# Layer 1 input projection: window-key/value and gate projection of the first token tile moved ahead of the second tile, with its weight split, copies and semaphore turns reordered

A Trainium2 kernel in raw Bass, reviewed for correctness before it was run.

## The reference

~~~python
import jax, jax.numpy as jnp
from jax import lax
import numpy as np
D_MODEL = 1024
BATCH = 1
SEQ = 256
DEPTH = 2
HEAD_DIM = 64
D_MIX = D_MODEL
CONV_WIDTH = D_MIX // 2
N_CONV_GROUPS = CONV_WIDTH // HEAD_DIM
ATTN_WIDTH = D_MIX - CONV_WIDTH
N_Q_HEADS = ATTN_WIDTH // HEAD_DIM
N_KV_GROUPS = 2
Q_PER_KV = N_Q_HEADS // N_KV_GROUPS
KV_WIDTH = N_KV_GROUPS * HEAD_DIM
N_GATES = 3
CMP_LEN = 32
CMP_STRIDE = 16
CMP_HIDDEN = 256
SLC_LEN = 64
SLC_TOPK = 16
WINDOW = 512
Q_CHUNK = 32
ROPE_THETA = 500000.0
ROPE_DIM = HEAD_DIM // 4
CONV_K = 3
FFN_CONV_K = 3
D_FF = 2816
ALPHA = (2.0 * DEPTH) ** 0.25
BETA = (8.0 * DEPTH) ** -0.25
NEG = -1e30
BIG = 1e9
kernel_name = 'hymba_shortconv_nsa_convffn_deepnorm'
def _in_split_points():
    sizes = [CONV_WIDTH] * 3 + [ATTN_WIDTH] + [KV_WIDTH] * 6 + [N_Q_HEADS * N_GATES]
    return [int(v) for v in np.cumsum(sizes)[:-1]], int(sum(sizes))
def _layer_norm(x, g, b, eps=1e-5):
    x32 = x.astype(jnp.float32)
    mu = jnp.mean(x32, -1, keepdims=True)
    var = jnp.mean(jnp.square(x32 - mu), -1, keepdims=True)
    return ((x32 - mu) * lax.rsqrt(var + eps) * g + b).astype(x.dtype)
def _head_rmsnorm(y, g, eps=1e-6):
    B, T, W = y.shape
    y32 = y.astype(jnp.float32).reshape(B, T, W // HEAD_DIM, HEAD_DIM)
    y32 = y32 * lax.rsqrt(jnp.mean(jnp.square(y32), -1, keepdims=True) + eps)
    return (y32.reshape(B, T, W) * g).astype(y.dtype)
def _causal_dwconv(z, w):
    K = w.shape[0]
    T = z.shape[1]
    zp = jnp.pad(z, ((0, 0), (K - 1, 0), (0, 0)))
    return sum(zp[:, k:k + T] * w[k] for k in range(K))
def _rope_tables(T):
    half = ROPE_DIM // 2
    inv_freq = ROPE_THETA ** (-(np.arange(half, dtype=np.float32) * 2.0 / ROPE_DIM))
    ang = jnp.arange(T, dtype=jnp.float32)[:, None] * jnp.asarray(inv_freq, jnp.float32)[None]
    return jnp.cos(ang)[:, None, :], jnp.sin(ang)[:, None, :]
def _partial_rope(x, cos, sin):
    half = ROPE_DIM // 2
    x1, x2, xp = x[..., :half], x[..., half:ROPE_DIM], x[..., ROPE_DIM:]
    rot = jnp.concatenate([x1 * cos - x2 * sin, x2 * cos + x1 * sin], -1).astype(x.dtype)
    return jnp.concatenate([rot, xp], -1)
def _masked_softmax(s, mask):
    s32 = jnp.where(mask, s.astype(jnp.float32), NEG)
    return jnp.where(mask, jax.nn.softmax(s32, axis=-1), 0.0)
def _slc_aggregation(T):
    nc = T // CMP_STRIDE - CMP_LEN // CMP_STRIDE + 1
    ns = T // SLC_LEN
    sc = np.arange(nc)[:, None] * CMP_STRIDE
    ss = np.arange(ns)[None, :] * SLC_LEN
    ov = np.clip(np.minimum(sc + CMP_LEN, ss + SLC_LEN) - np.maximum(sc, ss), 0, None)
    return jnp.asarray(ov / CMP_LEN, dtype=jnp.float32)
def _compress(a, pe, w1, b1, w2, b2):
    B, G, T, dk = a.shape
    r = CMP_LEN // CMP_STRIDE
    nsub = T // CMP_STRIDE
    nc = nsub - r + 1
    sub = a.reshape(B, G, nsub, CMP_STRIDE, dk)
    blocks = jnp.concatenate([sub[:, :, j:j + nc] for j in range(r)], axis=3)
    blocks = (blocks + pe).reshape(B, G, nc, CMP_LEN * dk)
    return jax.nn.gelu(blocks @ w1 + b1) @ w2 + b2
def _nsa(q, kc, vc, ks, vs, kw, vw, gates, pe, w1, b1, w2, b2):
    B, T, H, dk = q.shape
    G, R = N_KV_GROUPS, Q_PER_KV
    scale = dk ** -0.5
    qg = q.reshape(B, T, G, R, dk).transpose(0, 2, 3, 1, 4)
    to_g = lambda a: a.transpose(0, 2, 1, 3)
    k_cmp = _compress(to_g(kc), pe[0], w1[0], b1[0], w2[0], b2[0])
    v_cmp = _compress(to_g(vc), pe[1], w1[1], b1[1], w2[1], b2[1])
    nc = k_cmp.shape[2]
    cmp_end = jnp.arange(nc) * CMP_STRIDE + CMP_LEN - 1
    agg = _slc_aggregation(T)
    ns = T // SLC_LEN
    topk = min(SLC_TOPK, ns)
    kb_s = to_g(ks).reshape(B, G, ns, SLC_LEN, dk)
    vb_s = to_g(vs).reshape(B, G, ns, SLC_LEN, dk)
    pad = ((0, 0), (0, 0), (WINDOW, 0), (0, 0))
    kw_p = jnp.pad(to_g(kw), pad)
    vw_p = jnp.pad(to_g(vw), pad)
    blk = jnp.arange(ns)
    gather = jax.vmap(jax.vmap(lambda kb, ix: kb[ix]))
    def chunk(s):
        t = s + jnp.arange(Q_CHUNK)
        qc = lax.dynamic_slice_in_dim(qg, s, Q_CHUNK, axis=3) * scale
        sc = jnp.einsum('bgrqd,bgcd->bgrqc', qc, k_cmp)
        p_cmp = _masked_softmax(sc, cmp_end[None, :] <= t[:, None])
        o_cmp = jnp.einsum('bgrqc,bgcd->bgrqd', p_cmp, v_cmp)
        imp = jnp.einsum('bgrqc,cs->bgqs', p_cmp, agg)
        tb = t // SLC_LEN
        forced = (blk[None] == 0) | (blk[None] == tb[:, None]) | (blk[None] == tb[:, None] - 1)
        score = jnp.where(forced, BIG, imp)
        score = jnp.where(blk[None] <= tb[:, None], score, -BIG)
        _, idx = lax.top_k(score, topk)
        ks_sel = gather(kb_s, idx)
        vs_sel = gather(vb_s, idx).reshape(B, G, Q_CHUNK, topk * SLC_LEN, dk)
        ss = jnp.einsum('bgrqd,bgqnld->bgrqnl', qc, ks_sel).reshape(B, G, R, Q_CHUNK, topk * SLC_LEN)
        key_pos = idx[..., None] * SLC_LEN + jnp.arange(SLC_LEN)
        ms = (key_pos <= t[:, None, None]).reshape(B, G, 1, Q_CHUNK, topk * SLC_LEN)
        o_slc = jnp.einsum('bgrqm,bgqmd->bgrqd', _masked_softmax(ss, ms), vs_sel)
        kwin = lax.dynamic_slice_in_dim(kw_p, s, Q_CHUNK + WINDOW, axis=2)
        vwin = lax.dynamic_slice_in_dim(vw_p, s, Q_CHUNK + WINDOW, axis=2)
        wpos = s - WINDOW + jnp.arange(Q_CHUNK + WINDOW)
        mw = (wpos[None] <= t[:, None]) & (wpos[None] > t[:, None] - WINDOW) & (wpos[None] >= 0)
        sw = jnp.einsum('bgrqd,bgkd->bgrqk', qc, kwin)
        o_win = jnp.einsum('bgrqk,bgkd->bgrqd', _masked_softmax(sw, mw), vwin)
        return o_cmp, o_slc, o_win
    starts = jnp.arange(T // Q_CHUNK) * Q_CHUNK
    o_c, o_s, o_w = lax.map(chunk, starts)
    unchunk = lambda o: o.transpose(1, 0, 4, 2, 3, 5).reshape(B, T, H, dk)
    g = jax.nn.sigmoid(gates.astype(jnp.float32))
    out = g[..., 0:1] * unchunk(o_c) + g[..., 1:2] * unchunk(o_s) + g[..., 2:3] * unchunk(o_w)
    return out.astype(q.dtype).reshape(B, T, H * dk)
def setup_inputs(seed: int = 0) -> dict:
    key = jax.random.key(seed)
    ks = jax.random.split(key, 20)
    _, in_cols = _in_split_points()
    nrm = lambda k, shape, s: jax.random.normal(k, shape, jnp.float32) * s
    L = DEPTH
    return {
        'x': nrm(ks[0], (BATCH, SEQ, D_MODEL), 1.0),
        'w_in': nrm(ks[1], (L, D_MODEL, in_cols), D_MODEL ** -0.5),
        'short_conv_w': nrm(ks[2], (L, CONV_K, CONV_WIDTH), CONV_K ** -0.5),
        'cmp_pe': nrm(ks[3], (L, 2, CMP_LEN, HEAD_DIM), 0.02),
        'cmp_w1': nrm(ks[4], (L, 2, CMP_LEN * HEAD_DIM, CMP_HIDDEN), (CMP_LEN * HEAD_DIM) ** -0.5),
        'cmp_b1': nrm(ks[5], (L, 2, CMP_HIDDEN), 0.01),
        'cmp_w2': nrm(ks[6], (L, 2, CMP_HIDDEN, HEAD_DIM), CMP_HIDDEN ** -0.5),
        'cmp_b2': nrm(ks[7], (L, 2, HEAD_DIM), 0.01),
        'head_norm_g': 1.0 + nrm(ks[8], (L, D_MIX), 0.02),
        'w_out': nrm(ks[9], (L, D_MIX, D_MODEL), BETA * D_MIX ** -0.5),
        'ln1_g': 1.0 + nrm(ks[10], (L, D_MODEL), 0.02),
        'ln1_b': nrm(ks[11], (L, D_MODEL), 0.01),
        'w_up': nrm(ks[12], (L, D_MODEL, 2 * D_FF), D_MODEL ** -0.5),
        'ffn_conv_w': nrm(ks[13], (L, FFN_CONV_K, 2 * D_FF), FFN_CONV_K ** -0.5),
        'ffn_conv_b': nrm(ks[14], (L, 2 * D_FF), 0.01),
        'w_down': nrm(ks[15], (L, D_FF, D_MODEL), BETA * D_FF ** -0.5),
        'ln2_g': 1.0 + nrm(ks[16], (L, D_MODEL), 0.02),
        'ln2_b': nrm(ks[17], (L, D_MODEL), 0.01),
    }
def reference(x, w_in, short_conv_w, cmp_pe, cmp_w1, cmp_b1, cmp_w2, cmp_b2, head_norm_g,
              w_out, ln1_g, ln1_b, w_up, ffn_conv_w, ffn_conv_b, w_down, ln2_g, ln2_b):
    B, T, _ = x.shape
    split_points, _ = _in_split_points()
    cos, sin = _rope_tables(T)
    for i in range(DEPTH):
        proj = x @ w_in[i]
        (b_g, c_g, h, q, kc, vc, k_s, v_s, k_w, v_w, gates) = jnp.split(proj, split_points, axis=-1)
        conv_out = b_g * _causal_dwconv(c_g * h, short_conv_w[i])
        heads = lambda a, n: a.reshape(B, T, n, HEAD_DIM)
        q = _partial_rope(heads(q, N_Q_HEADS), cos, sin)
        kc = _partial_rope(heads(kc, N_KV_GROUPS), cos, sin)
        k_s = _partial_rope(heads(k_s, N_KV_GROUPS), cos, sin)
        k_w = _partial_rope(heads(k_w, N_KV_GROUPS), cos, sin)
        attn_out = _nsa(q, kc, heads(vc, N_KV_GROUPS), k_s, heads(v_s, N_KV_GROUPS), k_w,
                        heads(v_w, N_KV_GROUPS), gates.reshape(B, T, N_Q_HEADS, N_GATES),
                        cmp_pe[i], cmp_w1[i], cmp_b1[i], cmp_w2[i], cmp_b2[i])
        mixed = _head_rmsnorm(jnp.concatenate([conv_out, attn_out], -1), head_norm_g[i])
        x = _layer_norm(ALPHA * x + mixed @ w_out[i], ln1_g[i], ln1_b[i])
        u = _causal_dwconv(x @ w_up[i], ffn_conv_w[i]) + ffn_conv_b[i]
        val, gate = u[..., :D_FF], u[..., D_FF:]
        x = _layer_norm(ALPHA * x + (jax.nn.silu(gate) * val) @ w_down[i], ln2_g[i], ln2_b[i])
    return x
_drawn_inputs = setup_inputs
def setup_inputs(seed=0):
    import zlib
    import numpy as np
    out = dict(_drawn_inputs(seed))
    spreads = {}
    factors = {'cmp_pe': 6.867,
     'cmp_b1': 8.0,
     'cmp_b2': 7.064,
     'head_norm_g': 5.526,
     'ln1_b': 3.385,
     'ffn_conv_b': 8.0,
     'ln2_b': 3.494}
    for name, (base, spread) in spreads.items():
        noise = np.random.default_rng([zlib.crc32(name.encode()), seed]).standard_normal(out[name].shape)
        drawn = base * np.exp(spread * noise) if base else spread * noise
        out[name] = __import__('jax').numpy.asarray(drawn.astype(out[name].dtype))
    for name, factor in factors.items():
        out[name] = (out[name] * factor).astype(out[name].dtype)
    return out
~~~

## The kernel before

This version passed the check below.

Parts that the change does not touch are left out, as marked.

~~~python
from contextlib import ExitStack
import concourse.bass as bass
import numpy as np
from concourse import mybir
P = 128
D_MODEL, SEQ, DEPTH, HEAD = 1024, 256, 2, 64
KT = D_MODEL // P
TT = SEQ // P
CONV_W, ATTN_W, KV_W = 512, 512, 128
NH, NG = ATTN_W // HEAD, 2
NPAIR = NH // NG
ROPE = HEAD // 4
NBLK = SEQ // 16 - 1
NJ = 16
CMP_HID = 256
D_FF = 2816
STEPS = D_FF // (2 * P)
ALPHA = (2.0 * DEPTH) ** 0.25
SCALE = HEAD ** -0.5
MASKED = -1e30
Q0, KV0, KW0, G0COL = 3 * CONV_W, 3 * CONV_W + ATTN_W, 3 * CONV_W + ATTN_W + 4 * KV_W, 3 * CONV_W + ATTN_W + 6 * KV_W
NGATE = NH * 3
UNIT = 2048
RAWS, SLOTS = 3, 6
CONV_U = (5, 6, 9, 12, 13, 14)
W1_U = ((7, 8), (10, 11))
U_OUT, U_FFN = 15, 19
NU = U_FFN + 3 * STEPS
def raw_of(L, u):
    return (L * NU + u) % RAWS
def slot_of(L, u):
    return (L * NU + u) % SLOTS
N_ATT = 12
C_ID, C_CM, C_CC, C_SS = 0, 128, 256, 288
C_MA, C_M01, C_BM, C_BLK = 320, 350, 380, 388
C_ALL = C_BLK + 2
# ... lines 37 to 72 left out
ATT = att_units()
O_READY = [2, 4, 8, 12]
OUT_ORDER = (0, 1, 4, 5, 6, 7, 2, 3), tuple(range(8))
CREDIT = 1
FY_CREDIT = 4
H_CREDIT = 2
SUM_CREDIT = 4
JOINED = 3
def build(nc, x, w_in, short_conv_w, cmp_pe, cmp_w1, cmp_b1, cmp_w2, cmp_b2, head_norm_g, w_out, ln1_g, ln1_b,
          w_up, ffn_conv_w, ffn_conv_b, w_down, ln2_g, ln2_b, consts, out):
    fp32, f32r, bf16 = mybir.dt.float32, mybir.dt.float32r, mybir.dt.bfloat16
    ALU, ACT, AX = mybir.AluOpType, mybir.ActivationFunctionType, mybir.AxisListType
    with ExitStack() as ctx:
        def sb(name, shape, dt=fp32):
            return ctx.enter_context(nc.sbuf_tensor(name, shape, dt))
        def sem(name):
            return ctx.enter_context(nc.semaphore(name))
# ... lines 90 to 162 left out
        CMP_BANK, CONV_BANK, NORM_BANK, HEADS_BANK = 4, (4, 5, 4, 5, 5, 5), (3, 5), (4, 7)
        XT_BANK, MIX_BANK, X1T_BANK, ROWS_BANK, FFN_BANK = (4, 6), ((3, 4), (0, 1)), (4, 2), (6, 0), ((0, 1), (2, 3))
        JOINED_BANK = (6, 7, 4, 5)
        bank = [ctx.enter_context(nc.psum_tensor(f"bank{i}", [P, 512], fp32)) for i in range(8)]
# ... lines 167 to 177 left out
        par_T, par_ready, gates_in = sem("par_T"), sem("par_ready"), sem("gates_in")
        x_ready, xT_done, xT_hi, xT_lo = sem("x_ready"), sem("xT_done"), sem("xT_hi"), [sem("xT_lo0"), sem("xT_lo1")]
        x1_ready, x1T_done, x1T_hi, x1T_lo = sem("x1_ready"), sem("x1T_done"), sem("x1T_hi"), [sem("x1T_lo0"), sem("x1T_lo1")]
        proj_done, qkv_copied, rope_done = sem("proj_done"), sem("qkv_copied"), sem("rope_done")
        qkT_done, qkT_copied, qkT_hi = sem("qkT_done"), sem("qkT_copied"), sem("qkT_hi")
        blocks_in, blocks_hi, blocks_lo = sem("blocks_in"), sem("blocks_hi"), sem("blocks_lo")
# ... lines 184 to 201 left out
        silu_done, h_done, h_hi, h_lo = sem("silu_done"), sem("h_done"), sem("h_hi"), sem("h_lo")
        y2_done = sem("y2_done")
        passed = sem("passed")
        dve_seq, pool_seq = sem("dve_seq"), sem("pool_seq")
        def joined(s):
            return not isinstance(s, int) or s >= JOINED
        def up_source(s, odd, v, c):
            return up_y[:, 2 * v + c, :] if joined(s) else bank[4 + 2 * odd + v][:, SEQ * c:SEQ * (c + 1)]
        def sums_before(L, s):
            return 4 * (L * (STEPS - JOINED) + s - JOINED)
        def xT_turn(L, t, b):
            return 4 * L + (2 * t + b if L else t + 2 * b) + 1
        def out_unit_of(k):
            return U_OUT + (0, 3, 1, 2)[k // 2]
        def mix_turn(L, j, t=0):
            if j < 4:
                return 12 * L + (j + 1 if j < 2 else j + 5)
            return 12 * L + j + (5 if t else -1)
        def raw_round(L, u, i=0):
            return (L * NU + u) // RAWS + 2 * i
        def slot_round(L, u, i=0):
            return (L * NU + u) // SLOTS + i
        def unit_used(eng, L, u, i=0):
            eng.wait_ge(slot_free[slot_of(L, u)], CREDIT + slot_round(L, u, i) + 1)
        def split_hi(act, L, u, i=0):
            act.wait_ge(raw_in[raw_of(L, u)], 16 * (raw_round(L, u, i) + 1))
            act.wait_ge(slot_free[slot_of(L, u)], CREDIT + slot_round(L, u, i))
            nc.scalar.activation(ring_hi[slot_of(L, u)][:], raw[raw_of(L, u)][:], ACT.Copy).then_inc(hi_done, 1)
        def split_lo(eng, L, u, i=0):
            eng.wait_ge(hi_done, L * NU + u + 6 * i + 1)
            eng.tensor_tensor(ring_lo[slot_of(L, u)][:], raw[raw_of(L, u)][:], ring_hi[slot_of(L, u)][:].bitcast(fp32),
                              ALU.subtract).then_inc(split_done[raw_of(L, u)], 1)
        def kw_pieces(L):
            slot, src = slot_of(L, 4), raw[raw_of(L, 4)][:].rearrange("p (k n) -> p k n", k=KT)
            halves = [r[slot][:, 0:(KT - 1) * (256 + NGATE)].rearrange("p (k n) -> p k n", k=KT - 1) for r in (ring_hi, ring_lo)]
            return [([h[:, :, 0:256] for h in halves], src[:, 0:KT - 1, :]),
                    ([h[:, :, 256:] for h in halves], gate_w[:, 0:KT - 1, :]),
                    ([kw_last[:, a, 0:256] for a in range(2)], src[:, KT - 1, :]),
                    ([kw_last[:, a, 256:] for a in range(2)], gate_w[:, KT - 1, :])]
        def bcast(ap, axis, shape):
            return ap.unsqueeze(axis).to_broadcast(shape)
        def settled(eng):
            eng.sem_inc(passed, 1)
        block = ctx.enter_context(nc.Block())
        @block.sync
        def _(sp):
            def load(L, u, i, src, **view):
                dst = raw[raw_of(L, u)][:]
                if view:
                    dst = dst.rearrange(view.pop("to"), **view)
                sp.wait_ge(split_done[raw_of(L, u)], CREDIT + raw_round(L, u, i))
                settled(sp)
                sp.dma_start(dst, src).then_inc(raw_in[raw_of(L, u)], 16)
            def of(w, L):
                return w[bass.ds(L, 1)].rearrange("o a b -> (o a) b")
# ... lines 257 to 272 left out
            for L in range(DEPTH):
# ... lines 274 to 276 left out
                if L == 0:
                    for half, landed in enumerate((first_in, raw_in[0])):
                        src = of(w_in, 0)[2 * P * half:2 * P * (half + 1), Q0:Q0 + 512].rearrange("(k p) n -> p k n", p=P)
                        sp.dma_start(raw[0][:, 1024 * half:1024 * (half + 1)].rearrange("p (k n) -> p k n", k=2), src).then_inc(landed, 16)
                        load_x(half, 0)
                    load_x(0, 1)
# ... lines 283 to 288 left out
                sp.wait_ge(stage_free, CREDIT + L)
                sp.dma_start(gate_w[:], of(w_in, L)[:, G0COL:G0COL + NGATE].rearrange("(k p) n -> p k n", p=P)).then_inc(gate_in, 16)
                sp.dma_start(ffn_stage[:, 0:3, :], of(ffn_conv_w, L).rearrange("k (c p) -> c k p", p=P)).then_inc(par_in, 16)
                sp.dma_start(ffn_stage[:, 3, :], ffn_conv_b[bass.ds(L, 1)].rearrange("o (c p) -> (o c) p", p=P)).then_inc(par_in, 16)
# ... lines 293 to 319 left out
            for t in range(TT):
                for n in range(2):
                    sp.wait_ge(x_ready, 4 * DEPTH + 2 * t + n + 1)
                    cols = slice(512 * n, 512 * (n + 1))
                    sp.dma_start(out[0, P * t:P * (t + 1), cols], x_tok[:, t, cols]).then_inc(out_done, 16)
            sp.wait_ge(out_done, 16 * 2 * TT)
        @block.scalar
        def _(act):
# ... lines 328 to 331 left out
            def first_high(u, half):
                act.wait_ge(first_in if u + half == 0 else raw_in[u], 16)
                cols = slice(1024 * half, 1024 * (half + 1))
                nc.scalar.activation(ring_hi[u][:, cols], raw[u][:, cols], ACT.Copy).then_inc((first_hi[u], hi_done)[half], 1)
            def x_high(L, banks, t, done, hi, halves=(0, 1)):
                for b in halves:
                    act.wait_ge(done, xT_turn(L, t, b) if done is xT_done else 4 * L + 2 * t + b + 1)
                    nc.scalar.activation(xh[:, 4 * b:4 * b + 4, P * t:P * (t + 1)],
                                         bank[banks[t] + b][:].rearrange("p (k n) -> p k n", k=4),
                                         ACT.Copy).then_inc(hi, 1)
            def copy_q(L, t):
                if t == 0:
                    act.wait_ge(proj_done, 3 * L + 1)
                else:
                    unit_used(act, L, 1)
                nc.scalar.activation(qkv[:, t, 0:512].rearrange("p (i g d) -> p g i d", i=NPAIR, g=NG),
                                     bank[t][:].rearrange("p (g i d) -> p g i d", i=NPAIR, g=NG),
                                     ACT.Copy).then_inc(qkv_copied, 1)
            def kv_slots(t):
                return qkv[:, t, 512:1280].rearrange("p (b a f) -> p b a f", b=2, a=3)
            def copy_kv(L, t):
                if t == 0:
                    act.wait_ge(proj_done, 3 * L + 2)
                else:
                    unit_used(act, L, 3)
                for b in range(2):
                    ins = nc.scalar.activation(kv_slots(t)[:, b, 0:2, :],
                                               bank[2 + t][:].rearrange("p (a b f) -> p b a f", a=2, b=2)[:, b], ACT.Copy)
                ins.then_inc(qkv_copied, 1)
            def split_kw_hi(L):
                act.wait_ge(raw_in[raw_of(L, 4)], 16 * (raw_round(L, 4) + 1))
                act.wait_ge(slot_free[slot_of(L, 4)], CREDIT + slot_round(L, 4))
                act.wait_ge(gate_in, 16 * (L + 1))
                for (hi, _), src in kw_pieces(L):
                    ins = nc.scalar.activation(hi, src, ACT.Copy)
                ins.then_inc(hi_done, 1)
            def copy_kw(L, t):
                if t == 0:
                    act.wait_ge(proj_done, 3 * L + 3)
                else:
                    unit_used(act, L, 4)
                nc.scalar.activation(egate[:, t, :], bank[4 + t][:, 256:256 + NGATE], ACT.Exp, scale=-1.0).then_inc(gates_in, 1)
                nc.scalar.activation(kv_slots(t)[:, :, 2, :], bank[4 + t][:, 0:256].rearrange("p (b f) -> p b f", b=2),
                                     ACT.Copy).then_inc(qkv_copied, 1)
            def copy_c(L, pair):
                unit_used(act, L, CONV_U[3 * pair])
# ... lines 378 to 416 left out
            def copy_cmp(L):
                act.wait_ge(vc_done, 2 * L + 2)
                nc.scalar.activation(acc[:, 1, :], bank[CMP_BANK][:], ACT.Copy).then_inc(vc_copied, 1)
            def mix_high(j, dst, src):
                nc.scalar.activation(dst, src, ACT.Copy, scale=par[:, j:j + 1]).then_inc(mix_hi, 1)
            def mix_conv(L, pair):
                act.wait_ge(conv_norm, 2 * L + pair + 1)
# ... lines 424 to 440 left out
            def ffn_step(L, s, odd, value, gate, h_user, units, dst=None):
                G = L * STEPS + s
# ... lines 443 to 481 left out
            for L in range(DEPTH):
                if L == 0:
                    first_high(0, 0)
                    x_high(L, XT_BANK, 0, xT_done, xT_hi, (0,))
                    first_high(0, 1)
                    x_high(L, XT_BANK, 1, xT_done, xT_hi, (0,))
                    x_high(L, XT_BANK, 0, xT_done, xT_hi, (1,))
                    for half in range(2):
                        first_high(1, half)
                    x_high(L, XT_BANK, 1, xT_done, xT_hi, (1,))
                    for u in (2, 3):
                        split_hi(act, L, u)
                    split_kw_hi(L)
                else:
                    x_high(L, XT_BANK, 0, xT_done, xT_hi)
                    split_hi(act, L, 3)
                    split_kw_hi(L)
                    x_high(L, XT_BANK, 1, xT_done, xT_hi)
                copy_q(L, 0)
                split_hi(act, L, 5)
                copy_kv(L, 0)
                copy_q(L, 1)
                split_hi(act, L, 6)
                split_hi(act, L, 7)
                copy_kv(L, 1)
                act.wait_ge(par_T, L + 1)
                for v in range(2):
                    nc.scalar.activation(
                        ffn_par[:, :, v].rearrange("p s c k -> p k s c"),
                        bank[6][:, 0:176].rearrange("p (k v s c) -> p k v s c", k=4, v=2, c=2)[:, :, v], ACT.Copy)
                nc.scalar.activation(par[:], bank[6][:, 176:232], ACT.Copy).then_inc(par_ready, 1)
                split_hi(act, L, 8)
                copy_kw(L, 0)
                split_hi(act, L, 9)
                copy_kw(L, 1)
                split_hi(act, L, 10)
                copy_c(L, 0)
                for b, (dst, src) in enumerate(((qTh[:, 0:2, :], bank[6]), (qTh[:, 2:4, :], bank[7]), (kTh[:], bank[0]))):
                    act.wait_ge(qkT_done, 4 * L + b + 1)
                    nc.scalar.activation(dst.rearrange("p i n -> p (i n)"), src[:], ACT.Copy).then_inc(qkT_hi, 1)
                for kv in range(2):
                    act.wait_ge(blocks_in, 2 * L + kv + 1)
                    nc.scalar.activation(blocks_h[kv], blocks[kv], ACT.Copy).then_inc(blocks_hi, 1)
                split_hi(act, L, 11)
                conv_init(L, 0)
# ... lines 527 to 532 left out
                for g in range(NG):
                    rows = slice(HEAD * g, HEAD * (g + 1))
                    ins = nc.scalar.activation(kcTh[rows, g, :], bank[2][rows, 384:384 + NBLK], ACT.Copy)
                ins.then_inc(kc_hi, 1)
# ... lines 537 to 647 left out
        def _(dve):
            V = nc.vector
# ... lines 650 to 652 left out
            V.memset(warm[:], 1.0).then_inc(warm_ready, 1)
            dve.sem_inc(x_ready, 4)
            def first_low(u, half):
                if half == 0:
                    dve.wait_ge(first_hi[u], 1)
                else:
                    dve.wait_ge(hi_done, u + 1)
                cols = slice(1024 * half, 1024 * (half + 1))
                V.tensor_tensor(ring_lo[u][:, cols], raw[u][:, cols], ring_hi[u][:, cols].bitcast(fp32),
                                ALU.subtract).then_inc((first_lo[u], split_done[u])[half], 1)
            def masks():
                dve.wait_ge(ident_in, 16)
                V.tensor_copy(ident_b[:], ident).then_inc(masks_ready, 1)
                dve.wait_ge(const_in, 16)
                V.tensor_copy(cmask_b[:], cst[:, C_CM:C_CM + P]).then_inc(masks_ready, 1)
                dve.wait_ge(const_ready, 4)
            def x_low(L, banks, t, hi, lo, halves=(0, 1)):
                for b in halves:
                    dve.wait_ge(hi, xT_turn(L, t, b) if hi is xT_hi else 4 * L + 2 * t + b + 1)
                    dst = slice(4 * b, 4 * b + 4), slice(P * t, P * (t + 1))
                    V.tensor_tensor(xl[:, dst[0], dst[1]], bank[banks[t] + b][:].rearrange("p (k n) -> p k n", k=4),
                                    xh[:, dst[0], dst[1]].bitcast(fp32), ALU.subtract).then_inc(lo, 1)
            def rope(L, t, chain):
                dve.wait_ge(qkv_copied, 6 * L + 5 + t)
                head = qkv[:, t, 0:14 * HEAD].rearrange("p (h d) -> p h d", d=HEAD)
                cc = bcast(cst[:, C_CC + 16 * t:C_CC + 16 * t + 16], 1, [P, 14, 16])
                ss = cst[:, C_SS + 16 * t:C_SS + 16 * t + 16]
                if t:
                    dve.wait_ge(rope_done, 2 * L + t)
                V.tensor_tensor(rope_a, head[:, :, 0:16], cc, ALU.mult)
                V.tensor_tensor(rope_b[:, :, 0:8], head[:, :, 8:16], bcast(ss[:, 0:8], 1, [P, 14, 8]), ALU.mult)
                chain.mark(V.tensor_tensor(rope_b[:, :, 8:16], head[:, :, 0:8], bcast(ss[:, 8:16], 1, [P, 14, 8]), ALU.mult))
                chain.wait()
                V.tensor_tensor(head[:, :, 0:16], rope_a, rope_b, ALU.add).then_inc(rope_done, 1)
            def conv_taps(L, pair, chain):
                dve.wait_ge(y_init, 2 * L + pair + 1)
# ... lines 689 to 773 left out
            def softmax_cmp(L, chain):
# ... lines 775 to 784 left out
                chain.wait()
                V.tensor_tensor(flat, flat, bcast(cmax[:], 2, [P, TT * NH, NBLK]), ALU.subtract).then_inc(cmax_done, 1)
            def scale_cmp(L, chain):
                sc = cprobs.rearrange("p (t h c) -> p t h c", t=TT, h=NH)
# ... lines 789 to 828 left out
            def normalise_conv(L, pair):
                dve.wait_ge(bc_done, 2 * L + pair + 1)
                half = conv_o[:, 2 * pair:2 * pair + 2, :].rearrange("p c n -> p (c n)")
                V.tensor_tensor(half, half, bank[NORM_BANK[pair]][:], ALU.mult).then_inc(conv_norm, 1)
            def mix_low(j, lo, hi, src):
                V.scalar_tensor_tensor(lo, src, par[:, j:j + 1], hi.bitcast(fp32), ALU.mult, ALU.subtract).then_inc(mix_lo, 1)
            def mix_conv_low(L, pair):
                for m in range(2):
# ... lines 837 to 871 left out
            def ffn_step(L, s, odd, value, gate, units, hi=None, lo=None):
                G = L * STEPS + s
# ... lines 874 to 895 left out
                for u in units[0:1]:
                    if u:
                        split_lo(V, *u)
                dve.wait_ge(silu_done, G + 1)
                y = ffn_y[:, odd].rearrange("p v c n -> p v (c n)")
                V.tensor_tensor(y[:, 0], y[:, 0], y[:, 1], ALU.mult).then_inc(h_done, 1)
                for u in units[1:2]:
                    if u:
                        split_lo(V, *u)
                dve.wait_ge(h_hi, G + 1)
                hi, lo = (hTh[:, odd], hTl[:, odd]) if hi is None else (hi, lo)
                V.tensor_tensor(lo.rearrange("p c n -> p (c n)"), y[:, 0], hi.rearrange("p c n -> p (c n)").bitcast(fp32),
                                ALU.subtract).then_inc(h_lo, 1)
                for u in units[2:3]:
                    if u:
                        split_lo(V, *u)
            chain = Chain(dve, dve_seq)
            for L in range(DEPTH):
                if L == 0:
                    first_low(0, 0)
                    x_low(L, XT_BANK, 0, xT_hi, xT_lo[0], (0,))
                    first_low(0, 1)
                    x_low(L, XT_BANK, 1, xT_hi, xT_lo[1], (0,))
                    x_low(L, XT_BANK, 0, xT_hi, xT_lo[0], (1,))
                    for half in range(2):
                        first_low(1, half)
                    x_low(L, XT_BANK, 1, xT_hi, xT_lo[1], (1,))
                    split_lo(V, L, 2)
                    split_lo(V, L, 3)
                    masks()
                else:
                    x_low(L, XT_BANK, 1, xT_hi, xT_lo[1])
                dve.wait_ge(hi_done, L * NU + 5)
                for (hi, lo), src in kw_pieces(L):
                    ins = V.tensor_tensor(lo, src, hi.bitcast(fp32), ALU.subtract)
                ins.then_inc(split_done[raw_of(L, 4)], 1)
                for u in (5, 6, 7, 8):
                    split_lo(V, L, u)
                dve.wait_ge(par_ready, L + 1)
                for t in range(TT):
                    rope(L, t, chain)
                split_lo(V, L, 9)
                for b, (dst, hi, src) in enumerate(((qTl[:, 0:2, :], qTh[:, 0:2, :], bank[6]), (qTl[:, 2:4, :], qTh[:, 2:4, :], bank[7]),
                                                    (kTl[:], kTh[:], bank[0]))):
                    dve.wait_ge(qkT_hi, 3 * L + b + 1)
                    V.tensor_tensor(dst.rearrange("p i n -> p (i n)"), src[:], hi.rearrange("p i n -> p (i n)").bitcast(fp32),
                                    ALU.subtract).then_inc(qkT_copied, 1)
                dve.wait_ge(qkT_done, 4 * L + 4)
                for kv in range(2):
                    tok = bank[1][:, 256 * kv:256 * (kv + 1)].rearrange("p (g c r) -> p r g c", g=NG, r=8)
                    for half in range(2):
                        pos = par[:, 24 + 16 * kv + 8 * half:32 + 16 * kv + 8 * half]
                        ins = V.tensor_tensor(blocks[kv][:, 8 * half:8 * half + 8, :].rearrange("p r (g c) -> p r g c", g=NG),
                                              tok[:, :, :, half:half + NBLK],
                                              pos.unsqueeze(2).unsqueeze(3).to_broadcast([P, 8, NG, NBLK]), ALU.add)
                    ins.then_inc(blocks_in, 1)
                for kv in range(2):
                    dve.wait_ge(blocks_hi, 2 * L + kv + 1)
                    V.tensor_tensor(blocks_l[kv], blocks[kv], blocks_h[kv].bitcast(fp32), ALU.subtract).then_inc(blocks_lo, 1)
                dve.wait_ge(gates_in, 2 * L + 2)
                gates = egate[:].rearrange("p t n -> p (t n)")
                chain.mark(V.tensor_scalar(gates, gates, 1.0, None, ALU.add))
                conv_gate(L, 0)
                maxima(L, 0, chain)
                split_lo(V, L, 10)
                maxima(L, 1, chain)
                hidden(L, 0, chain)
                split_lo(V, L, 11)
                conv_taps(L, 0, chain)
                conv_product(L, 0)
                dve.wait_ge(kc_hi, L + 1)
                for g in range(NG):
                    rows = slice(HEAD * g, HEAD * (g + 1))
                    ins = V.tensor_tensor(kcTl[rows, g, :], bank[2][rows, 384:384 + NBLK], kcTh[rows, g, :].bitcast(fp32), ALU.subtract)
                ins.then_inc(cmp_copied, 1)
# ... lines 971 to 1025 left out
                head_squares(L, 1)
                split_lo(V, L, 20)
                scale_heads(L, 1)
                residual(L, 0, 0, 0, MIX_BANK, chain)
# ... lines 1030 to 1041 left out
                for u in range(21, 25):
                    split_lo(V, L, u)
                ffn_step(L, 0, 0, (19, 0), (20, 0), [(L, 25), (L, 26)])
                ffn_step(L, 1, 1, (21, 0), (22, 0), [(L, 27), (L, 28)])
# ... lines 1046 to 1049 left out
                last = (STEPS - 5) // 2
                following = [(L + 1, u) for u in range(3)] if L + 1 < DEPTH else []
                ffn_step(L, STEPS - 2, 1, (26, last), (27, last), [(L, NU - 2), (L, NU - 1)] + following[0:1])
                ffn_step(L, STEPS - 1, 0, (29, last), (30, last), [None, None] + following[1:2], last_hTh, last_hTl)
                for n in range(2):
                    residual(L, 1, 0, n, FFN_BANK, chain)
                moments(L, 1, 0, chain)
                centre(L, 1, 0, chain)
                normalise(L, 1, 0, x_ready, chain)
                residual(L, 1, 1, 0, FFN_BANK, chain)
                if L + 1 < DEPTH:
                    x_low(L + 1, XT_BANK, 0, xT_hi, xT_lo[0])
                    split_lo(V, L + 1, 2)
                residual(L, 1, 1, 1, FFN_BANK, chain)
                moments(L, 1, 1, chain)
                centre(L, 1, 1, chain)
                if L + 1 < DEPTH:
                    split_lo(V, L + 1, 3)
                normalise(L, 1, 1, x_ready, chain)
        @block.tensor
        def _(pe):
            def mm3(dst, ah, al, bh, bl, start, stop, **kw):
                pe.matmul(dst, ah, bh, start=start, stop=False, **kw)
                pe.matmul(dst, ah, bl, start=False, stop=False, **kw)
                return pe.matmul(dst, al, bh, start=False, stop=stop, **kw)
            def wait_unit(L, u, i=0):
                pe.wait_ge(split_done[raw_of(L, u)], CREDIT + raw_round(L, u, i) + 1)
            def free_unit(ins, L, u):
                ins.then_inc(slot_free[slot_of(L, u)], 1)
            def w_view(L, u, k):
                return (ring_hi[slot_of(L, u)][:].rearrange("p (k n) -> p k n", k=k),
                        ring_lo[slot_of(L, u)][:].rearrange("p (k n) -> p k n", k=k))
            def transpose_x(L, ready, banks, t, done, halves=(0, 1)):
                for b in halves:
                    if L == 0 and ready is x_ready:
                        pe.wait_ge(x_in[t][b], 16)
                    else:
                        pe.wait_ge(ready, 4 * L + 2 * t + b + 1)
                    for k in range(4):
                        ins = pe.transpose(bank[banks[t] + b][:, P * k:P * (k + 1)],
                                           x_tok[:, t, P * (4 * b + k):P * (4 * b + k + 1)], ident)
                    ins.then_inc(done, 1)
            def conv_unit(L, idx, part, half=None):
                u = CONV_U[idx]
                if part == 0 and half in (None, 0):
                    wait_unit(L, u)
                    if idx < 2:
                        pe.wait_ge(qkv_copied, 6 * L + 5 + idx)
                    elif idx in (2, 4):
                        pe.wait_ge(c_copied, 2 * L + idx // 2)
                    else:
                        pe.wait_ge(z_done, 2 * L + idx // 2)
                wh, wl = w_view(L, u, KT)
                cols = slice(P * part, P * (part + 1))
                for k in range(KT) if half is None else range(4 * half, 4 * half + 4):
                    ins = mm3(bank[CONV_BANK[idx]][:, SEQ * part:SEQ * (part + 1)], wh[:, k, cols], wl[:, k, cols],
                              xh[:, k, :], xl[:, k, :], k == 0, k == KT - 1)
                if part and half in (None, 1):
                    free_unit(ins, L, u)
            def scores_pair(L, n):
                br, t, _, heads, kb = ATT[n]
# ... lines 1111 to 1115 left out
                keys = P * kb
                tok = slice(P * t, P * (t + 1))
                for j, h in enumerate(heads):
                    for a, (q, k) in enumerate(((qTh, kTh), (qTh, kTl), (qTl, kTh))):
                        for g in range(NG):
                            rows = slice(HEAD * g, HEAD * (g + 1))
                            pe.matmul(bank[g][:, keys * j:keys * (j + 1)], q[rows, h, tok], k[rows, br, 0:keys],
                                      start=j + a == 0, stop=False, skip_group_check=True)
                for g in range(NG):
# ... lines 1125 to 1272 left out
            def up(L, s, odd, value, gate):
# ... lines 1274 to 1294 left out
                G = L * STEPS + s
# ... lines 1296 to 1312 left out
            def down(L, s, odd, u):
                wait_unit(L, *u)
                pe.wait_ge(h_lo, H_CREDIT + L * STEPS + s + 1)
                for t in range(TT):
                    for c in range(2):
                        for n in range(2):
                            ins = down_product(L, s if isinstance(s, int) else None, odd, u[0], t, n, c)
                free_unit(ins, L, u[0])
            def down_last(L):
                first, mid, final = range(STEPS - 3, STEPS)
                def piece(s, t, n):
                    for c in range(2):
                        ins = down_product(L, s, s % 2, NU - STEPS + s, t, n, c)
                    return ins
                for s in (first, mid, final):
                    wait_unit(L, NU - STEPS + s)
                    pe.wait_ge(h_lo, H_CREDIT + L * STEPS + s + 1)
                    for n in range(2):
# ... lines 1331 to 1333 left out
                    if s == mid:
                        piece(first, 1, 0)
                piece(mid, 1, 0)
                piece(final, 1, 0).then_inc(y2_done, 1)
                free_unit(piece(first, 1, 1), L, NU - STEPS + first)
                free_unit(piece(mid, 1, 1), L, NU - STEPS + mid)
                if L + 1 < DEPTH:
                    transpose_x(L + 1, x_ready, XT_BANK, 0, xT_done, (0,))
                free_unit(piece(final, 1, 1), L, NU - STEPS + final)
                if L + 1 < DEPTH:
                    transpose_x(L + 1, x_ready, XT_BANK, 0, xT_done, (1,))
            def keep_busy(dst, count):
                for _ in range(count):
                    pe.matmul(dst[:], warm[:, 0:P], warm[:], start=True, stop=True)
            pe.wait_ge(warm_ready, 1)
            keep_busy(bank[7], 10)
            pe.wait_ge(ident_in, 16)
            pe.wait_ge(const_ready, 4)
            for L in range(DEPTH):
                if L == 0:
                    transpose_x(L, x_ready, XT_BANK, 0, xT_done, (0,))
                    keep_busy(bank[7], 6)
                in_order = [(t, first, b) for t in range(TT) for first in (0, 2) for b in range(2)] if L else \
                    [(t, first, b) for first in (0, 2) for b in range(2) for t in range(TT)]
                for t, first, b in in_order:
                    tok = slice(P * t, P * (t + 1))
                    u = first + b
                    if t == 0:
                        if L == 0 and u < 2:
                            pe.wait_ge(first_lo[u], 1)
                        else:
                            wait_unit(L, u)
                    if first == 0:
                        pe.wait_ge(xT_lo[t], 2 * L + b + 1)
                    wh, wl = w_view(L, u, 4)
                    for kk in range(4):
                        k = 4 * b + kk
                        if L + t == 0 and u < 2 and kk == 2:
                            if u == 0:
                                transpose_x(L, x_ready, XT_BANK, 1, xT_done, (0,))
                                transpose_x(L, x_ready, XT_BANK, 0, xT_done, (1,))
                            wait_unit(L, u)
                        ins = mm3(bank[first + t][:], xh[:, k, tok], xl[:, k, tok], wh[:, kk, :], wl[:, kk, :],
                                  k == 0, k == KT - 1)
                    if t:
                        free_unit(ins, L, u)
                    elif b:
                        ins.then_inc(proj_done, 1)
                    if L + t + u == 0:
                        transpose_x(L, x_ready, XT_BANK, 1, xT_done, (1,))
                    elif L and t == 0 and u == 2:
                        transpose_x(L, x_ready, XT_BANK, 1, xT_done)
                pe.wait_ge(par_in, 16 * 8 * (L + 1))
                settled(pe)
                nf = 4 * STEPS
                for k in range(4):
                    pe.transpose(bank[6][:, nf * k:nf * (k + 1)], ffn_stage[:, k, :], ident[0:nf, 0:nf])
                pe.transpose(bank[6][:, 4 * nf:4 * nf + 56], par_stage[:], ident[0:56, 0:56]).then_inc(par_T, 1)
                wait_unit(L, 4)
                wide = 256 + NGATE
                wh, wl = (r[slot_of(L, 4)][:, 0:(KT - 1) * wide].rearrange("p (k n) -> p k n", k=KT - 1) for r in (ring_hi, ring_lo))
                for t in range(TT):
                    tok = slice(P * t, P * (t + 1))
                    for k in range(KT):
                        hi, lo = (wh[:, k, :], wl[:, k, :]) if k < KT - 1 else (kw_last[:, 0, :], kw_last[:, 1, :])
                        ins = mm3(bank[4 + t][:, 0:wide], xh[:, k, tok], xl[:, k, tok], hi, lo, k == 0, k == KT - 1)
                    if t:
                        free_unit(ins, L, 4)
                    else:
                        ins.then_inc(proj_done, 1)
                for part in range(2):
                    conv_unit(L, 0, part)
                pe.wait_ge(par_ready, L + 1)
                for b in range(2):
                    for t in range(TT):
                        pe.wait_ge(rope_done, 2 * L + t + 1)
                        for m in range(2):
                            h = 2 * b + m
                            ins = pe.transpose(bank[6 + b][:, SEQ * m + P * t:SEQ * m + P * (t + 1)], qkv[:, t, P * h:P * (h + 1)], ident)
                    ins.then_inc(qkT_done, 1)
                for m in range(2):
                    for t in range(TT):
# ... lines 1416 to 1532 left out
_INS = ['x', 'w_in', 'short_conv_w', 'cmp_pe', 'cmp_w1', 'cmp_b1', 'cmp_w2', 'cmp_b2', 'head_norm_g', 'w_out', 'ln1_g',
        'ln1_b', 'w_up', 'ffn_conv_w', 'ffn_conv_b', 'w_down', 'ln2_g', 'ln2_b']
def kernel(**inputs):
# ... lines 1536 to 1539 left out
    for name in _INS:
        a = np.ascontiguousarray(inputs[name])
        arrays[f"in_{name}"] = a
        args.append(nc.dram_tensor(f"in_{name}", a.shape, mybir.dt.from_np(a.dtype), kind="ExternalInput").ap())
    arrays["in_consts"] = shape_constants()
    args.append(nc.dram_tensor("in_consts", (P, C_ALL), mybir.dt.float32, kind="ExternalInput").ap())
    args.append(nc.dram_tensor("out_0", (1, SEQ, D_MODEL), mybir.dt.float32, kind="ExternalOutput").ap())
# ... lines 1547 to 1549 left out
~~~

## The change

At the boundary between the layers, TensorE waits for the second token tile of x to be normalised before it can transpose and project it. The change fills that wait in layer 1 by projecting the window keys, values and gates of token tile 0 first, with the transposes of tile 1 placed inside that projection. The low half of unit 4 is therefore split earlier on VectorE, before the last residual of layer 0, and ScalarE copies the result out right after `copy_kv(L, 0)`. `kw_turn` gives the new `qkv_copied` counts, and layer 0 keeps its order.

~~~diff
--- before.py
+++ after.py
@@ -210,8 +210,10 @@
         def sums_before(L, s):
             return 4 * (L * (STEPS - JOINED) + s - JOINED)
         def xT_turn(L, t, b):
             return 4 * L + (2 * t + b if L else t + 2 * b) + 1
+        def kw_turn(L, t):
+            return 6 * L + (3 + 3 * t if L else 5 + t)
         def out_unit_of(k):
             return U_OUT + (0, 3, 1, 2)[k // 2]
         def mix_turn(L, j, t=0):
             if j < 4:
@@ -499,8 +501,10 @@
                     x_high(L, XT_BANK, 1, xT_done, xT_hi)
                 copy_q(L, 0)
                 split_hi(act, L, 5)
                 copy_kv(L, 0)
+                if L:
+                    copy_kw(L, 0)
                 copy_q(L, 1)
                 split_hi(act, L, 6)
                 split_hi(act, L, 7)
                 copy_kv(L, 1)
@@ -510,9 +514,10 @@
                         ffn_par[:, :, v].rearrange("p s c k -> p k s c"),
                         bank[6][:, 0:176].rearrange("p (k v s c) -> p k v s c", k=4, v=2, c=2)[:, :, v], ACT.Copy)
                 nc.scalar.activation(par[:], bank[6][:, 176:232], ACT.Copy).then_inc(par_ready, 1)
                 split_hi(act, L, 8)
-                copy_kw(L, 0)
+                if L == 0:
+                    copy_kw(L, 0)
                 split_hi(act, L, 9)
                 copy_kw(L, 1)
                 split_hi(act, L, 10)
                 copy_c(L, 0)
@@ -672,9 +677,9 @@
                     dst = slice(4 * b, 4 * b + 4), slice(P * t, P * (t + 1))
                     V.tensor_tensor(xl[:, dst[0], dst[1]], bank[banks[t] + b][:].rearrange("p (k n) -> p k n", k=4),
                                     xh[:, dst[0], dst[1]].bitcast(fp32), ALU.subtract).then_inc(lo, 1)
             def rope(L, t, chain):
-                dve.wait_ge(qkv_copied, 6 * L + 5 + t)
+                dve.wait_ge(qkv_copied, kw_turn(L, t))
                 head = qkv[:, t, 0:14 * HEAD].rearrange("p (h d) -> p h d", d=HEAD)
                 cc = bcast(cst[:, C_CC + 16 * t:C_CC + 16 * t + 16], 1, [P, 14, 16])
                 ss = cst[:, C_SS + 16 * t:C_SS + 16 * t + 16]
                 if t:
@@ -908,8 +913,13 @@
                                 ALU.subtract).then_inc(h_lo, 1)
                 for u in units[2:3]:
                     if u:
                         split_lo(V, *u)
+            def split_kw_lo(L):
+                dve.wait_ge(hi_done, L * NU + 5)
+                for (hi, lo), src in kw_pieces(L):
+                    ins = V.tensor_tensor(lo, src, hi.bitcast(fp32), ALU.subtract)
+                ins.then_inc(split_done[raw_of(L, 4)], 1)
             chain = Chain(dve, dve_seq)
             for L in range(DEPTH):
                 if L == 0:
                     first_low(0, 0)
@@ -922,14 +932,11 @@
                     x_low(L, XT_BANK, 1, xT_hi, xT_lo[1], (1,))
                     split_lo(V, L, 2)
                     split_lo(V, L, 3)
                     masks()
+                    split_kw_lo(L)
                 else:
                     x_low(L, XT_BANK, 1, xT_hi, xT_lo[1])
-                dve.wait_ge(hi_done, L * NU + 5)
-                for (hi, lo), src in kw_pieces(L):
-                    ins = V.tensor_tensor(lo, src, hi.bitcast(fp32), ALU.subtract)
-                ins.then_inc(split_done[raw_of(L, 4)], 1)
                 for u in (5, 6, 7, 8):
                     split_lo(V, L, u)
                 dve.wait_ge(par_ready, L + 1)
                 for t in range(TT):
@@ -1059,13 +1066,13 @@
                 residual(L, 1, 1, 0, FFN_BANK, chain)
                 if L + 1 < DEPTH:
                     x_low(L + 1, XT_BANK, 0, xT_hi, xT_lo[0])
                     split_lo(V, L + 1, 2)
+                    split_lo(V, L + 1, 3)
+                    split_kw_lo(L + 1)
                 residual(L, 1, 1, 1, FFN_BANK, chain)
                 moments(L, 1, 1, chain)
                 centre(L, 1, 1, chain)
-                if L + 1 < DEPTH:
-                    split_lo(V, L + 1, 3)
                 normalise(L, 1, 1, x_ready, chain)
         @block.tensor
         def _(pe):
             def mm3(dst, ah, al, bh, bl, start, stop, **kw):
@@ -1093,9 +1100,9 @@
                 u = CONV_U[idx]
                 if part == 0 and half in (None, 0):
                     wait_unit(L, u)
                     if idx < 2:
-                        pe.wait_ge(qkv_copied, 6 * L + 5 + idx)
+                        pe.wait_ge(qkv_copied, kw_turn(L, idx))
                     elif idx in (2, 4):
                         pe.wait_ge(c_copied, 2 * L + idx // 2)
                     else:
                         pe.wait_ge(z_done, 2 * L + idx // 2)
@@ -1352,12 +1359,29 @@
             for L in range(DEPTH):
                 if L == 0:
                     transpose_x(L, x_ready, XT_BANK, 0, xT_done, (0,))
                     keep_busy(bank[7], 6)
+                wide = 256 + NGATE
+                kw_hi, kw_lo = (r[slot_of(L, 4)][:, 0:(KT - 1) * wide].rearrange("p (k n) -> p k n", k=KT - 1) for r in (ring_hi, ring_lo))
+                def project_kw(t):
+                    if t == 0:
+                        wait_unit(L, 4)
+                    tok = slice(P * t, P * (t + 1))
+                    for k in range(KT):
+                        if L and t == 0 and k == KT - 3:
+                            transpose_x(L, x_ready, XT_BANK, 1, xT_done)
+                        hi, lo = (kw_hi[:, k, :], kw_lo[:, k, :]) if k < KT - 1 else (kw_last[:, 0, :], kw_last[:, 1, :])
+                        ins = mm3(bank[4 + t][:, 0:wide], xh[:, k, tok], xl[:, k, tok], hi, lo, k == 0, k == KT - 1)
+                    if t:
+                        free_unit(ins, L, 4)
+                    else:
+                        ins.then_inc(proj_done, 1)
                 in_order = [(t, first, b) for t in range(TT) for first in (0, 2) for b in range(2)] if L else \
                     [(t, first, b) for first in (0, 2) for b in range(2) for t in range(TT)]
                 for t, first, b in in_order:
                     tok = slice(P * t, P * (t + 1))
+                    if L and t and first + b == 0:
+                        project_kw(0)
                     u = first + b
                     if t == 0:
                         if L == 0 and u < 2:
                             pe.wait_ge(first_lo[u], 1)
@@ -1380,28 +1404,16 @@
                     elif b:
                         ins.then_inc(proj_done, 1)
                     if L + t + u == 0:
                         transpose_x(L, x_ready, XT_BANK, 1, xT_done, (1,))
-                    elif L and t == 0 and u == 2:
-                        transpose_x(L, x_ready, XT_BANK, 1, xT_done)
                 pe.wait_ge(par_in, 16 * 8 * (L + 1))
                 settled(pe)
                 nf = 4 * STEPS
                 for k in range(4):
                     pe.transpose(bank[6][:, nf * k:nf * (k + 1)], ffn_stage[:, k, :], ident[0:nf, 0:nf])
                 pe.transpose(bank[6][:, 4 * nf:4 * nf + 56], par_stage[:], ident[0:56, 0:56]).then_inc(par_T, 1)
-                wait_unit(L, 4)
-                wide = 256 + NGATE
-                wh, wl = (r[slot_of(L, 4)][:, 0:(KT - 1) * wide].rearrange("p (k n) -> p k n", k=KT - 1) for r in (ring_hi, ring_lo))
-                for t in range(TT):
-                    tok = slice(P * t, P * (t + 1))
-                    for k in range(KT):
-                        hi, lo = (wh[:, k, :], wl[:, k, :]) if k < KT - 1 else (kw_last[:, 0, :], kw_last[:, 1, :])
-                        ins = mm3(bank[4 + t][:, 0:wide], xh[:, k, tok], xl[:, k, tok], hi, lo, k == 0, k == KT - 1)
-                    if t:
-                        free_unit(ins, L, 4)
-                    else:
-                        ins.then_inc(proj_done, 1)
+                for t in range(L and 1, TT):
+                    project_kw(t)
                 for part in range(2):
                     conv_unit(L, 0, part)
                 pe.wait_ge(par_ready, L + 1)
                 for b in range(2):
~~~

## The check

The check is the build for the chip, then a run in the instruction-level simulator with its race detector on. The run must end, and the outputs must be finite and agree with the reference within bounds. The ways it can end:

A. it passes
B. a data race: two accesses to the same memory (SBUF, PSUM or DRAM) that nothing orders, a PSUM bank conflict among them
C. a semaphore race: a wait that different increments can meet, or an increment or clear that is not ordered with a wait and can change what the wait sees
D. deadlock or hang: instructions wait on each other for ever, whether the build finds the cycle, the simulator stops, or the run times out
E. NaN or inf turns up in an output or on the way
F. wrong values: finite, but they differ from the reference by more than the check allows
G. a read of memory that was never written or still holds another tile's data, or an access out of bounds
H. the build refuses the kernel: no space, an operand or instruction that the hardware rules do not allow, or a check of the builder such as low-precision accumulation
I. the chip stops the program with an error

## The review, before the run

**Deadlock at the layer boundary (highest risk).** VectorE now stops in `split_kw_lo(L + 1)` before `residual(L, 1, 1, 1)`, waiting for `hi_done` at 52+5 = 57.
- ScalarE reaches that count after `x_high(1, t=0)`, `split_hi(1,3)` and `split_kw_hi(1)`.
- The old VectorE order already waited for `x_high(1, t=0)` at this point, so ScalarE's layer 0 work does not depend on the remaining tile 1 normalisation.
- Units 55 and 56 use slots 1 and 2, last held by units 49 and 50. `down_last` frees both before it waits on `x_ready`. Nine frees plus the credit give 10, the count waited for.
- Unit 56 uses raw 2. Its load waits for the split of unit 53, which is `following[1:2]` in the last `ffn_step`, earlier on VectorE.
- `gate_in` for layer 1 depends on SP lines partly not shown. The visible gate is `stage_free`, for staging buffers consumed early in layer 0.

**TensorE progress.**
- `project_kw(0)` waits for `split_done[2]` ≥ 1+18+1 = 20. Raw 2 has 19 splits up to unit 56, plus the credit.
- At k = 5 it waits for `x_ready` 7 and 8. VectorE produces these in `normalise(0,1,1)` with no need of the unfinished projection.
- ScalarE then meets `xT_done` 7 and 8 and continues. No cycle exists.

**`proj_done`.** Layer 1 still increments in the order q, kv, kw, giving 4, 5, 6. These match `3 * L + 1`, `+2` and `+3`.

**`qkv_copied`.**
- Layer 0 stays at kw = 5 and 6.
- Layer 1 goes q0 = 7, kv0 = 8, kw0 = 9, q1 = 10, kv1 = 11, kw1 = 12. `kw_turn(1, t)` is 9 and 12, which is right for `rope` and for `conv_unit`.
- An unseen wait on `6*L+3` or `6*L+4` would change meaning. One on `6*L+5` or `6*L+6` would still cover tile 0 or everything. TensorE's later work follows `rope_done`, hence count 12.

**PSUM.**
- Bank 4 held the tile 0 transpose. TensorE has passed `pe.wait_ge(xT_lo[t], 2 * L + b + 1)` for both halves before `project_kw(0)`, so both readers are finished.
- ScalarE reads bank 4 after `proj_done` 6. `conv_unit(L, 0)` overwrites it only after `qkv_copied` 9.
- The transposes at k = 5 go to banks 6 and 7. The Trainium skill's PSUM page says a starting matmul clears written bits only in its own bank, so the open group in bank 4 survives. Layer 0 already interleaves transposes this way.
- Bank 2 is written after `split_lo(1,2)`, which follows `residual(0,1,1,0)`. Bank 3 is written only after `xT_lo[1]`, hence after `residual(0,1,1,1)`.
- Moving `split_lo(1,3)` earlier removes no protection from either bank.

**SBUF.**
- `ring_lo[2]` and `kw_last` are written after `hi_done`, which follows ScalarE's `slot_free` wait, so the old TensorE reads are complete.
- `raw[2]` is reloaded only on `split_done` 20.
- ScalarE writes `xh` columns 128–255 while `project_kw(0)` reads columns 0–127.
- `copy_kw(1,0)` writes `qkv` and `egate` after the tile 1 `x_high`, so after layer 0's normalisation. `gates_in` still reaches 2L+2.

**VectorE chain.** Removing the split between `centre` and `normalise` is safe: tile 0, and layer 1, already ran the two back to back.

**Layer 0.** `range(L and 1, TT)` covers both tiles, the transpose condition is false, and `split_kw_lo(0)` follows `masks()` as before.

**Build and numerics.** `project_kw` runs in the same trip that sets `kw_hi` and `kw_lo`, and 7·280 = 1960 fits 2048. Products and their accumulation order are unchanged.

The least trusted place is the new VectorE wait in `split_kw_lo(L + 1)`, because part of the SP load order is not shown. Next is any hidden wait on an intermediate `qkv_copied` value.

Chances: A 88%, B 4%, C 1%, D 4%, E 0.5%, F 1%, G 0.5%, H 0.8%, I 0.2%.
Forecast: A

## The result

The version passed the check. It also gave the right result on a Trainium2 chip.

## An earlier try

An earlier version of this change failed with a data race:

~~~text
RaceCondition: Single-core race (core 0)
READ(qkv) without proper synchronization with prior op WRITE(qkv) which is Activation instruction #270, but this READ is only synchronized with Activation instructions through #269.
Prior Instruction I-959 : ACT Activation wait:S[proj_done]>=4 out=[dt.float32@qkv_set:[[2560, 128], [64, 2], [128, 4], [1, 64]]] in=[dt.float32@bank0_set:[[512, 128], [1, 512]], 0, 1, 0] func=ActivationFunctionType.Copy  update:S[qkv_copied]++1
Current Instruction I-2288 : DVE TensorScalarPtr out=[dt.float32@x_tok_set+1024:[[2048, 128], [1, 512]]] in=[dt.float32@x_tok_set+1024:[[2048, 128], [1, 512]], dt.float32@mv_set+2:[[4, 128], [1, 1]], dt.float32@qkv_set:[[2560, 128], [1, 512]]] op0=AluOpType.subtract reverse0=False op1=AluOpType.mult reverse1=False apply_transpose=False is_tensor_scalar_addr=False is_scalar_tensor_tensor=True is_tensor_tensor_scan=False negate_second_output=False  update:S[dve_seq]++1
~~~

From that version to this one:

~~~diff
--- before.py
+++ after.py
@@ -492,21 +492,20 @@
                         first_high(1, half)
                     x_high(L, XT_BANK, 1, xT_done, xT_hi, (1,))
                     for u in (2, 3):
                         split_hi(act, L, u)
                     split_kw_hi(L)
                 else:
                     x_high(L, XT_BANK, 0, xT_done, xT_hi)
                     split_hi(act, L, 3)
                     split_kw_hi(L)
+                    x_high(L, XT_BANK, 1, xT_done, xT_hi)
                 copy_q(L, 0)
-                if L:
-                    x_high(L, XT_BANK, 1, xT_done, xT_hi)
                 split_hi(act, L, 5)
                 copy_kv(L, 0)
                 if L:
                     copy_kw(L, 0)
                 copy_q(L, 1)
                 split_hi(act, L, 6)
                 split_hi(act, L, 7)
                 copy_kv(L, 1)
                 act.wait_ge(par_T, L + 1)
~~~

## Which parts matter

Each of these was run through the same check:

- the change without its part at lines 514 to 676 (from `copy_kw(L, 0)`) of the kernel before: failed with a data race ("RaceCondition: Single-core race (core 0) / WRITE(egate) without proper synchronization with prior op WRITE(egate) which is Activation instruction #276, but this WRITE is only synchronized with Activation instructions through #273. / Prior Instruction I-971 : ACT Activation wait:S[proj_done]>=6 out=[dt.float32@egate_set:[[48, 128], [1, 24]]] in=[dt.float32@bank4_set+256:[[512, 128], [1, 24]], 0, -1, 0] func=ActivationFunctionType.Exp  update:S[gates_in]++1")

## Why

The riskiest place is the buffer `qkv` at the layer boundary, and the earlier try decides it. The tool's reader is a VectorE instruction that works in place on `x_tok` tile 1, using `mv` as scalar and 512 columns of `qkv` as second operand. So the layer norm still reads `qkv` while layer 1 starts. The writer waits for `proj_done` ≥ 4 = 3·1+1, which is `copy_q(1, 0)`.

In the earlier try ScalarE ran `split_kw_hi(L)` and then `copy_q(L, 0)`. Count 4 comes from TensorE's tile 0 projection, which needs tile 0's splits and weights but not the end of tile 1's norm. VectorE's last ScalarE wait was `hi_done` 57 in `split_kw_lo(1)`, raised by the last piece of `split_kw_hi`. That is #269, and the copy is #270. Nothing made the copy wait for the norm.

In this version `x_high(L, XT_BANK, 1, xT_done, xT_hi)` stands before `copy_q(L, 0)`, as in the kernel before. It waits for `xT_done` 7 and 8. Those follow transposes that wait for `x_ready` 7 and 8, which `normalise(0, 1, 1)` raises after the `qkv` reads in VectorE order. That wait on a transpose therefore also protects `qkv`.

Keeping that order creates no cycle:
- ScalarE, in code order: `x_high` of tile 0, `split_hi(1, 3)`, `split_kw_hi(1)`, `x_high` of tile 1, `copy_q(1, 0)`.
- VectorE, in code order: `x_low` of tile 0, `split_lo` of units 2 and 3, `split_kw_lo(1)`, then the rest of tile 1's layer 0 norm.
- TensorE, in code order: the tile 0 projections, `project_kw(0)` for k = 0 to 4, the tile 1 transposes, then k = 5 to 7.

The `hi_done` that VectorE needs comes before ScalarE's stop on tile 1. The `x_ready` that TensorE needs requires nothing from k = 5 on.

The early copy must also replace the old one. The run without the part at lines 514 to 676 kept both copies in layer 1, with `rope`'s old wait. Counting from the #269 above, in this order: #270–271 are `x_high`, #272 `copy_q`, #273 `split_hi(1, 5)`, #274–275 `copy_kv` and #276 the early Exp. The load for unit 8 reuses raw 0 after unit 5's split, which explains knowledge through #273 at the old copy's place. The second `egate` writer is thus very probably the duplicate Exp; the printed excerpt does not show it.

The counts agree with the order. Layer 1 gives q0 = 7, kv0 = 8, kw0 = 9, q1 = 10, kv1 = 11, kw1 = 12, and `kw_turn(1, t)` is 9 and 12. The old 11 and 12 would by count be late but safe. For tile 0 a value of 8 would by count let `conv_unit(L, 0)` overwrite bank 4 before `copy_kw(L, 0)` has read it, while `rope` would still be held by its earlier `par_ready` wait, which ScalarE meets after that copy (not run).

In PSUM, `project_kw(0)` overwrites bank 4 after both `xT_lo[0]` waits. `conv_unit(L, 0)` overwrites it again only after `qkv_copied` 9. The transposes inside the open group go to banks 6 and 7; by the Trainium skill's PSUM page a starting matmul clears bits only in its own bank.

The evidence does not settle the speed, nor which other moves inside the change are necessary; only one part was left out in a run.

## On a chip

The version also gave the right result on a Trainium2 chip, so nothing about correctness is open for that run; its speed there is not shown. The check already counts a PSUM bank conflict among its data races; on a chip one would matter, since the Trainium skill's PSUM page says a collision raises an error and mostly gives wrong data for colliding readers. This rests on that page and the stated chip result.

## The review in hindsight

The forecast A was right. The step nearest to the deciding place was "`copy_kw(1,0)` writes `qkv` and `egate` after the tile 1 `x_high`, so after layer 0's normalisation." The earlier try failed for want of the same order at `copy_q(1, 0)` (its `copy_kw(1, 0)` already followed the tile 1 `x_high`), and the deadlock walk rightly showed that keeping it closes no cycle.

One gap remains in that step. It names `copy_kw(1,0)` as the writer, but the first layer 1 writer of `qkv` is `copy_q(1, 0)`, and that was the copy that raced in the earlier try. The same `x_high` covers both, so the conclusion stands. The review also ranked the `split_kw_lo(L + 1)` wait as least trusted; the earlier try shows the order of ScalarE's tile 1 `x_high` before `copy_q(L, 0)` as a place where a small move breaks the kernel.

## What to carry to other kernels

When work of the next layer is pulled ahead, list every buffer that its copies write and look for a late reader in the layer before; a wait that names one buffer may be the only thing protecting another. Before moving a copy ahead of such a wait, find what the remaining wait orders: here `proj_done` 4 said nothing about the norm still reading `qkv`. When a step is moved for some trips only, check that its old place is disabled for those trips, as the `egate` race very probably shows.
